# A change to a kernel

A Trainium2 kernel in raw Bass. Each change is traced through the code before it is run; then its result is given, and at the end why.

## The inputs

From the reference program:

~~~python
D_MODEL = 1024
BATCH = 1
SEQ = 256
DEPTH = 1
DEC_BATCH = 1
DEC_SEQ = 512
PAST_LEN = 128
GRID_W = 64
D_MIX = D_MODEL
D_ATTN = D_MIX // 2
D_CONV = D_MIX - D_ATTN
HEAD_DIM = 64
N_HEADS = D_ATTN // HEAD_DIM
NA_ROWS_MAX = 8
NA_COLS = 16
CONV_WIDTH = 31
N_GROUPS = 4
EXPERTS_PER_GROUP = 8
N_EXPERTS = N_GROUPS * EXPERTS_PER_GROUP
TOP_K = 2
D_EXPERT = D_MODEL // 2
MOE_BLOCK = 128
EPS = 1e-6
D_IN = 3 * D_ATTN + 2 * D_CONV
kernel_name = 'hymba_natten_conformer_hmoe_encoder'
_drawn_inputs = setup_inputs
def setup_inputs(seed: int = 0) -> dict:
    key = jax.random.key(seed)
    ks = jax.random.split(key, 24)
    f32 = jnp.float32
    nrm = lambda k, s, sc: jax.random.normal(k, s, f32) * sc
    return {
        'x_prompt': nrm(ks[0], (BATCH, SEQ, D_MODEL), 1.0),
        'x_sample': nrm(ks[1], (DEC_BATCH, DEC_SEQ, D_MODEL), 1.0),
        'norm1_g': 1.0 + nrm(ks[2], (DEPTH, D_MODEL), 0.02),
        'w_in': nrm(ks[3], (DEPTH, D_MODEL, D_IN), D_MODEL ** -0.5),
        'rpb': nrm(ks[4], (DEPTH, N_HEADS, 2 * NA_ROWS_MAX - 1, 2 * NA_COLS - 1), 0.1),
        'attn_out_g': 1.0 + nrm(ks[5], (DEPTH, D_ATTN), 0.02),
        'conv_w': nrm(ks[6], (DEPTH, CONV_WIDTH, D_CONV), CONV_WIDTH ** -0.5),
        'conv_b': nrm(ks[7], (DEPTH, D_CONV), 0.02),
        'conv_ln_g': 1.0 + nrm(ks[8], (DEPTH, D_CONV), 0.02),
        'conv_ln_b': nrm(ks[9], (DEPTH, D_CONV), 0.02),
        'conv_out_g': 1.0 + nrm(ks[10], (DEPTH, D_CONV), 0.02),
        'w_out': nrm(ks[11], (DEPTH, D_MIX, D_MODEL), D_MIX ** -0.5),
        'norm2_g': 1.0 + nrm(ks[12], (DEPTH, D_MODEL), 0.02),
        'w_group': nrm(ks[13], (DEPTH, D_MODEL, N_GROUPS), D_MODEL ** -0.5),
        'b_group': nrm(ks[14], (DEPTH, N_GROUPS), 0.01),
        'w_expert': nrm(ks[15], (DEPTH, N_GROUPS, D_MODEL, EXPERTS_PER_GROUP), D_MODEL ** -0.5),
        'b_expert': nrm(ks[16], (DEPTH, N_GROUPS, EXPERTS_PER_GROUP), 0.01),
        'w_e_gate': nrm(ks[17], (DEPTH, N_EXPERTS, D_MODEL, D_EXPERT), D_MODEL ** -0.5),
        'w_e_up': nrm(ks[18], (DEPTH, N_EXPERTS, D_MODEL, D_EXPERT), D_MODEL ** -0.5),
        'w_e_down': nrm(ks[19], (DEPTH, N_EXPERTS, D_EXPERT, D_MODEL), D_EXPERT ** -0.5),
        'final_g': 1.0 + nrm(ks[20], (D_MODEL,), 0.02),
    }
def setup_inputs(seed=0):
    import zlib
    import numpy as np
    out = dict(_drawn_inputs(seed))
    spreads = {}
    factors = {'conv_ln_g': 2.76,
     'conv_out_g': 2.671,
     'b_group': 15.766,
     'b_expert': 15.764,
     'final_g': 8.711,
     'attn_out_g': 4.898,
     'conv_ln_b': 5.516,
     'norm2_g': 3.916}
    for name, (base, spread) in spreads.items():
        noise = np.random.default_rng([zlib.crc32(name.encode()), seed]).standard_normal(out[name].shape)
        drawn = base * np.exp(spread * noise) if base else spread * noise
        out[name] = __import__('jax').numpy.asarray(drawn.astype(out[name].dtype))
    for name, factor in factors.items():
        out[name] = (out[name] * factor).astype(out[name].dtype)
    return out
~~~

## The kernel

This version passes the check below. Parts that the changes do not touch are left out, as marked.

~~~python
from contextlib import ExitStack
import numpy as np
import concourse.bass as bass
from concourse import mybir
ALU = mybir.AluOpType
ACT = mybir.ActivationFunctionType
F32 = mybir.dt.float32
F32R = mybir.dt.float32r
I32 = mybir.dt.int32
U32 = mybir.dt.uint32
AX = mybir.AxisListType
P = 128
D = 1024
KD = D // P
GRID = 64
LS, LP = 512, 256
T = LS + LP
NT = T // P
NTS = LS // P
RS, RP = LS // GRID, LP // GRID
H, DH = 8, 64
DA = H * DH
JC = (D - DA) // P
TAPS = 31
HALO = TAPS // 2
# ... lines 26 to 28 left out
E = G * EG
F = 512
KF = F // P
BLK = 64
MAXB = 2 * T // BLK + E
NR = G + E
MAXN = T // BLK
SLOTS8 = NT + 2
MAXPAIRS = (MAXB - 7) // 2
PLACES = [((0, 3, 1), E - 3, 1), ((8, 27, 3), 6, -1), ((9, 25, 3), 12, -1), ((7, 26, 3), 19, -1), ((3, 7, 1), 20, 1), ((27, 32, 1), 24, 1)]
AT_ONCE = 3
NB = MAXB + 2
SLOTS = 3
CONSTS = 16 + len(PLACES)
RPBW = 127
RPBROWS = 15
VARIANTS = [(RS, 16, 0, 0, 32), (RS, 16, 16, 8, 32), (RS, 16, 48, 32, 32), (RP, 32, 0, 0, 64), (RP, 32, 32, 0, 64)]
NV = len(VARIANTS)
VARIANT_OF = [0, 1, 1, 2, 3, 4]
# ... lines 48 to 54 left out
V_LG, V_LB, V_GO = V_CB + JC, V_CB + 2 * JC, V_CB + 3 * JC
NVEC = V_GO + KD
CHUNKS = [("conv", 0), ("conv", 1), ("v", 0), ("v", 1), ("qk", 0), ("conv", 2), ("qk", 1), ("qk", 2), ("conv", 3), ("qk", 3)]
# ... lines 58 to 62 left out
OUT_COLS = 512
# ... lines 64 to 67 left out
OUT_BANK = [(2, 3, 5, 6, 7)[s % 5] if s < HALF else (7, 2, 3)[s % 3] for s in range(len(OUT))]
# ... lines 69 to 72 left out
    (kind, i), sub = CHUNKS[run // 2], run % 2
# ... lines 74 to 89 left out
ENGINES = dict(PE="win ht sc tn va inv mean var rows ssc asum po tnh lgt",
# ... lines 91 to 100 left out
HANDOVER, LANDING, PATIENCE, SWITCH = 0.13, 2.0, dict(DVE=0.25), 1.3
def parts():
    work, before = {}, {}
    def add(name, after, cost=None):
        work[name] = (COST[name[0]] if cost is None else cost, {d for d in after if d is not None})
    def in_line(name, after, cost=None, line=None):
        key = line or name[0]
        add(name, list(after) + [before.get(key)], cost)
        before[key] = name
    groups = list(GROUP_AT)
    for n, (c, g) in enumerate(groups):
        kind, i = CHUNKS[c]
# ... lines 113 to 195 left out
        after = [("wlo", n)]
# ... lines 197 to 219 left out
def plan():
# ... lines 221 to 224 left out
    for name, (_, after) in work.items():
        for d in after:
            followers.setdefault(d, []).append(name)
    ready, free, over, order, table = {e: {} for e in ENGINES}, dict.fromkeys(ENGINES, 0.0), {}, [], None
    def release(name):
        engine, at = ENGINE[name[0]], 5.0 if name[0] == "strip" else 0.0
# ... lines 231 to 237 left out
    while len(order) < len(work):
        now, engine = min((max(free[e], min(waiting.values())), e) for e, waiting in ready.items() if waiting)
# ... lines 240 to 245 left out
        if needs and needs != table:
            cost, table = cost + SWITCH, needs
# ... lines 248 to 255 left out
    at, n = {}, 0
# ... lines 257 to 264 left out
def taken_out():
    out, copies = {}, 0
    for (c, g), n in GROUP_AT.items():
        kind, i = CHUNKS[c]
# ... lines 269 to 276 left out
def copies_after(kind, i):
    c = CHUNKS.index((kind, i))
    return TAKEN_OUT[GROUP_AT[c, groups_of(c) - 1]][1]
def run_freed(run):
    c, sub = divmod(run, 2)
    return GROUP_AT[c, NT - 1 if CHUNKS[c][0] == "v" else 2 * sub + 1] + 1
# ... lines 283 to 290 stand in the diff
            return x_s[0].rearrange("(r c) d -> c r d", c=GRID)[n * t:n * t + n]
        n = P // RP
        return x_p[0].rearrange("(r c) d -> c r d", c=GRID)[n * (t - NTS):n * (t - NTS) + n]
    with ExitStack() as ctx:
        def sb(name, shape, dt=F32):
            return ctx.enter_context(nc.sbuf_tensor(name, shape, dt))
# ... lines 297 to 320 left out
        MID = 2 * ZW + 2 * CW + JC * T + 4 * NV * 256
# ... lines 322 to 324 left out
        big = sb("big", [P, MID + NT * DA + 3 * D])
# ... lines 326 to 337 left out
        h2 = mid[:, 0:NT * D].rearrange("p (t d) -> p t d", t=NT)
        x2T = mid[:, NT * D:NT * D + 2 * D].rearrange("p (b k n) -> p b k n", b=2, k=KD)
        slot2_gu, slot2_dn = big[:, (NT + 2) * D:(NT + 2) * D + 2 * KD * F], big[:, 0:KF * D]
        gus = [slot0[:, 0:2 * KD * F], slot1[:, 0:2 * KD * F], slot2_gu]
        dns = [slot0[:, 2 * KD * F:], slot1[:, 2 * KD * F:], slot2_dn]
        gate_w = [g[:, 0:KD * F].rearrange("p (k f) -> p k f", k=KD) for g in gus]
        up_w = [g[:, KD * F:].rearrange("p (k f) -> p k f", k=KD) for g in gus]
        down_w = [d.rearrange("p (k d) -> p k d", k=KF) for d in dns]
        taken_at = [(slot2_gu if t < 4 else slot2_dn)[:, 2 * (t % 4) * D:2 * (t % 4 + 1) * D].rearrange("p (j d) -> p j d", j=2)
# ... lines 347 to 358 stand in the diff
        neg_s = scr[:, 0:512].rearrange("p (e n) -> p e n", e=2)
        prob = scr[:, 512:1536].rearrange("p (b e n) -> p b e n", b=2, e=2)
        probT = scr[:, 1536:2048].rearrange("p (e n) -> p e n", e=2)
        sig = scr[:, 2048:2048 + T]
# ... lines 363 to 369 stand in the diff
        n2_column = sb("n2_column", [P, KD])
        ident = sb("ident", [P, P])
# ... lines 372 to 400 left out
        before = after(SLOTS8 * E)
# ... lines 402 to 404 left out
        both = spare[:, 2 * NT * BLK:2 * NT * BLK + SLOTS8 * E]
# ... lines 406 to 412 left out
        dest = sb("dest", [P, 2, NT], U32)
        lane = sb("lane", [P, P]); tile_at = sb("tile_at", [P, NT]); block_row = sb("block_row", [P, NB]); token = sb("token", [P, 2 * NT])
        lane_of = sb("lane_of", [P, 2, NT], U32)
        in_block = sb("in_block", [P, 2, NT]); block_at = sb("block_at", [P, 2, NT])
        row_hot = spare[:, 0:2 * NT * BLK].rearrange("p (a n) -> p a n", n=BLK)
        block_hot = junk[:, 0:2 * NT * NB].rearrange("p (a n) -> p a n", n=NB)
# ... lines 419 to 428 stand in the diff
        even = sb("even", [1, MAXPAIRS]); cnt2 = sb("cnt2", [1, 2])
        table = sb("table", [1, 4 * E + 2], I32)
        ps = ctx.enter_context(nc.psum_tensor("ps", [P, 8, 512], F32))
# ... lines 432 to 439 left out
        consts = sem("consts")
# ... lines 441 to 444 left out
        bias_ready, zero_out, ssc_ready = sem("bias_ready"), sem("zero_out"), sem("ssc_ready")
# ... lines 446 to 460 left out
        sq2, root2, h2_ready, x2t_done, x2t_ready, lg_done = (
# ... lines 462 to 465 left out
        h2_out, onehot_ready, idx_ps, idx_ready, idx_copied = (
            sem("h2_out"), sem("onehot_ready"), sem("idx_ps"), sem("idx_ready"), sem("idx_copied"))
# ... lines 468 to 470 left out
        xt_ps, xt_ready, y_done, y_evac = sem("xt_ps"), sem("xt_ready"), sem("y_done"), sem("y_evac")
        xb_in, y_out = ([sem(f"{what}{q}") for q in range(2)] for what in ("xb_in", "y_out"))
        to_copied, gates_hot, gates_ps, gate_copied = (
# ... lines 474 to 478 left out
        taken_in = [sem(f"taken_in{t}") for t in range(NT)]
        stored_added, xf_done = sem("stored_added"), sem("xf_done")
        tokens_out, late_copied, late_ready, late_y, late_done = (
# ... lines 482 to 503 left out
        def _(sp):
# ... lines 505 to 540 left out
            def load_w_out(n):
                part, cols = n // 2, slice(n % 2 * OUT_COLS, (n % 2 + 1) * OUT_COLS)
# ... lines 543 to 575 left out
            def load_expert(i, s):
# ... lines 577 to 583 left out
                sp.wait_ge(y_done, end)
# ... lines 585 to 594 left out
            for l in early[1]:
                load(1, *l)
# ... lines 597 to 603 stand in the diff
                    if l not in early[e]:
                        load(e, *l)
            sp.dma_start(fin_g, bass.AP(final_g.tensor, 0, [[0, P], [1, D]])).then_inc(norms_in, 16)
            sp.wait_ge(h2_out, 32 * NT)
# ... lines 608 to 613 left out
            for place in range(E // SLOTS * SLOTS, E):
                load_expert(place // SLOTS, place % SLOTS)
# ... lines 616 to 625 stand in the diff
            sp.wait_ge(out_done, 16 * NT)
        @block.gpsimd
        def _(pool):
            n_link = [0]
            def link(ins):
                n_link[0] += 1
                ins.then_inc(pch, 1)
                pool.wait_ge(pch, n_link[0])
            link(nc.gpsimd.memset(ident[:], 0.0))
            link(nc.gpsimd.memset(tri[:], 0.0))
            nc.gpsimd.memset(half_neg[:], -0.5).then_inc(consts, 1)
            nc.gpsimd.affine_select(out=ident[:], in_=ident[:], compare_op=ALU.not_equal, fill=1.0, base=0,
                                    pattern=[[-1, P]], channel_multiplier=1).then_inc(consts, 1)
            nc.gpsimd.affine_select(out=tri[:], in_=tri[:], compare_op=ALU.is_ge, fill=1.0, base=0,
                                    pattern=[[-1, P]], channel_multiplier=1).then_inc(consts, 1)
            nc.gpsimd.memset(ones[:], 1.0).then_inc(consts, 1)
            nc.gpsimd.iota(w8[:], [[-1, EG]], base=EG, channel_multiplier=0,
                           allow_small_or_imprecise_dtypes=True).then_inc(consts, 1)
            nc.gpsimd.iota(w4[:], [[-1, G]], base=G, channel_multiplier=0,
                           allow_small_or_imprecise_dtypes=True).then_inc(consts, 1)
            link(nc.gpsimd.iota(thr[:], [[BLK, MAXN]], base=0, channel_multiplier=0, allow_small_or_imprecise_dtypes=True))
            nc.gpsimd.memset(thr[:, 0:1], -1.0).then_inc(consts, 1)
            link(nc.gpsimd.memset(again[:], 1.0))
            nc.gpsimd.memset(again[:].rearrange("p (e t) -> p e t", t=SLOTS8)[:, :, 0:1], 0.0).then_inc(consts, 1)
            nc.gpsimd.iota(even[:], [[2, MAXPAIRS]], base=8, channel_multiplier=0,
                           allow_small_or_imprecise_dtypes=True).then_inc(consts, 1)
            nc.gpsimd.iota(lane[:], [[1, P]], base=0, channel_multiplier=0,
# ... lines 653 to 659 stand in the diff
            nc.gpsimd.memset(onesr[:], 1.0).then_inc(consts, 1)
            link(nc.gpsimd.iota(key_first, [[-1, E]], base=0, channel_multiplier=0, allow_small_or_imprecise_dtypes=True))
            nc.gpsimd.iota(key_first[:, 0:AT_ONCE], [[-BLK * MAXB, AT_ONCE]], base=-BLK * MAXB, channel_multiplier=0,
                           allow_small_or_imprecise_dtypes=True).then_inc(consts, 1)
            for (first, end, step), rank, by in PLACES:
                nc.gpsimd.iota(rank_at[:, first:end:step], [[by, len(range(first, end, step))]], base=rank, channel_multiplier=0,
                               allow_small_or_imprecise_dtypes=True).then_inc(consts, 1)
            nc.gpsimd.memset(ends[:, 0:1], 0.0).then_inc(consts, 1)
            def root(out, in_, scale, ready, n):
                link(nc.gpsimd.tensor_scalar(out, in_, scale, EPS, ALU.mult, ALU.add))
                nc.gpsimd.tensor_tensor(out, out, half_neg[:, 0:n], ALU.pow).then_inc(ready, 1)
            pool.wait_ge(consts, 1)
# ... lines 672 to 675 left out
            for v, (R, nq, q0, k0, nk) in enumerate(VARIANTS):
                n = min(nk, 48 - k0)
                lo = mask[:, v, :].rearrange("p (r c) -> p r c", r=R)[:, :, 0:n]
                link(nc.gpsimd.affine_select(out=lo, in_=lo, compare_op=ALU.is_ge, fill=NEG,
                                             base=R * (k0 - q0 + 8) + R - 1, pattern=[[0, R], [R, n]],
                                             channel_multiplier=-1))
                s = max(0, 16 - k0)
                hi = mask[:, v, :].rearrange("p (r c) -> p r c", r=R)[:, :, s:]
                nc.gpsimd.affine_select(out=hi, in_=hi, compare_op=ALU.is_ge, fill=NEG,
                                        base=R * (q0 - k0 + 7 - s), pattern=[[0, R], [-R, nk - s]],
# ... lines 686 to 692 stand in the diff
                    zero_rows(ZERO_AFTER[tuple(a[:2])], GROUP_AT[tuple(a[:2])])
                elif what == "roota":
# ... lines 695 to 702 left out
                elif what == "root2":
                    t, = a
                    pool.wait_ge(sq2, t + 1)
                    root(r2[:, t:t + 1], ss2[:, t:t + 1], 1.0 / D, root2, 1)
            def load_rows(b, q):
                nc.gpsimd.tensor_copy(idx_of[q][:], idx[:, bass.ds(b, 1)]).then_inc(idx_copied, 1)
                pool.wait_ge(idx_copied, b - 1)
                pool.sem_inc(pool_passed, 1)
                fetch(q)
            def fetch(q):
# ... lines 713 to 730 stand in the diff
                pool.wait_ge(idx_ready, q + 1)
                fetch(q)
            pool.wait_ge(table_ready, 1)
            pairs = pool.value_load(table[0:1, 3 * E:3 * E + 1], min_val=(E - 7) // 2, max_val=MAXPAIRS)
            rest = pool.value_load(table[0:1, 3 * E + 1:3 * E + 2], min_val=2, max_val=3)
            pool.wait_ge(idx_ready, 3)
            pool.wait_ge(y_evac, 1)
# ... lines 738 to 750 left out
            pool.wait_ge(xb_copied, 2 * pairs + 3)
# ... lines 752 to 754 left out
            pool.wait_ge(xb_copied, 2 * pairs + 5)
# ... lines 756 to 758 left out
            store_rows(2 * pairs + 3, 1)
            with pool.Fori(1, rest) as j:
                pool.wait_ge(xb_copied, 2 * pairs + j + 5)
                load_rows(2 * pairs + j + 5, 0)
                store_rows(2 * pairs + j + 3, 0)
                gate_column(2 * pairs + j + 4, 0)
            gate_column(2 * pairs + rest + 4, 1)
# ... lines 766 to 781 stand in the diff
        @block.tensor
        def _(pe):
            pe.wait_ge(consts, CONSTS)
            def turn_h(t):
# ... lines 786 to 788 left out
                for k in range(KD):
                    mm = pe.transpose(ps[:, 2 + 2 * (t % 3) + k // 4, (k % 4) * P:(k % 4 + 1) * P],
                                      xs[:, t % 2, k * P:(k + 1) * P], ident[:])
                mm.then_inc(xps, 1)
            for t in range(4):
                turn_h(t)
            def win(c, g, q):
                kind, i = CHUNKS[c]
# ... lines 797 to 804 left out
                for k in range(q * KD // parts, (q + 1) * KD // parts):
                    for m, (hi_w, hi_h) in enumerate(HI_LO):
                        flags = dict(start=(k == 0 and m == 0), stop=(k == KD - 1 and m == 2))
                        if kind == "v":
                            mm = pe.matmul(ps[:, n % 2, 0:2 * P], hT[:, k // 4, hi_h, k % 4, g * P:(g + 1) * P],
                                           split_of(2 * c)[:, :, hi_w, k, :], **flags)
                        else:
                            sub, cols, size = columns(g)
                            mm = pe.matmul(ps[:, n % 2, 0:size], w_split[:, sub, hi_w, k, :], hT[:, k // 4, hi_h, k % 4, cols], **flags)
                if q == parts - 1:
                    mm.then_inc(win_done, 1)
            def scores(k):
# ... lines 817 to 821 left out
                for e in range(2):
                    half = slice(e * DH, (e + 1) * DH)
# ... lines 824 to 830 left out
            def turn(k):
# ... lines 832 to 834 left out
                for e in range(2):
                    for c in range(2):
                        mm = pe.transpose(ps[:, 4, (2 * e + c) * P:(2 * e + c + 1) * P], prob[:, k % 2, e, c * P:(c + 1) * P],
# ... lines 838 to 976 left out
            pe.matmul(ps[:, 3, E:2 * E], token[0:E, 0:1].to_broadcast([E, P]), at_place, start=True, stop=True).then_inc(order_ps, 1)
            stay_busy(14)
            for a in range(2 * NT):
                if a % NT == 0:
                    pe.wait_ge(onehot_ready, a // NT + 1)
                for half in range(2):
                    mm = pe.matmul(ps[half * BLK:(half + 1) * BLK, 5, 0:NB], row_hot[:, a, :], block_hot[:, a, :],
                                   start=(a == 0), stop=(a == 2 * NT - 1))
            mm.then_inc(idx_ps, 1)
            stay_busy(6)
            pe.wait_ge(gates_hot, 1)
            for a in range(2 * NT):
                for half in range(2):
                    mm = pe.matmul(ps[half * BLK:(half + 1) * BLK, 2, 0:NB], row_hot[:, a, :], block_hot[:, a, :],
                                   start=(a == 0), stop=(a == 2 * NT - 1))
# ... lines 992 to 1009 stand in the diff
                elif h:
                    mm.then_inc(gu_half, 1)
            def turn_hidden(b, h):
                pe.wait_ge(hb_ready[h], b + 1)
                pe.sem_inc(pe_passed, 1)
                for k in range(KF // 2):
                    mm = pe.transpose(ps[:, 5 * (1 - h), k * BLK:(k + 1) * BLK],
                                      hb[:, h * FH + k:(h + 1) * FH:2], ident[0:BLK, 0:BLK])
                mm.then_inc(ht_ps[h], 1)
            def expert_block(b, s, target):
                pe.wait_ge(xt_ready, b + 1)
                for q in range(2):
                    for h in range(2):
                        gate_up(s, target, q, h)
                turn_hidden(b, 0)
                pe.wait_ge(xb_copied, b + 2)
# ... lines 1026 to 1038 stand in the diff
            pe.wait_ge(xb_copied, 1)
            turn_rows()
            stay_busy(3)
            def expert(place, s, target):
                n = pe.value_load(table[0:1, bass.ds(place, 1)], min_val=1, max_val=MAXN)
                first = pe.value_load(table[0:1, bass.ds(place + E, 1)], min_val=0, max_val=MAXB - 1)
                with pe.Fori(0, n) as j:
                    expert_block(first + j, s, target)
            with pe.Fori(0, E // SLOTS) as i:
                for s in range(SLOTS):
                    expert(SLOTS * i + s, s, 16 * i + 16)
# ... lines 1050 to 1063 stand in the diff
                for j in stored:
                    for half in range(2):
                        cols = slice(half * 512, (half + 1) * 512)
                        mm = pe.matmul(ps[:, 6 * (t % 2) + half, :], ident[:], taken_at[t][:, j, cols],
                                       start=False, stop=(j == stored[-1]))
                mm.then_inc(late_done, 1)
        @block.scalar
        def _(act):
            def hi_of_run(run):
# ... lines 1073 to 1077 left out
                nc.scalar.activation(split_of(run)[:, run % 2, 0], w_raw[:, run % 2], ACT.Copy).then_inc(hi_done, 1)
# ... lines 1079 to 1104 left out
            def take_out(c, g):
                kind, i = CHUNKS[c]
                n = GROUP_AT[c, g]
                act.wait_ge(win_done, n + 1)
                if kind == "conv":
                    _, cols, size = columns(g)
# ... lines 1111 to 1113 left out
                elif kind == "qk":
                    sub, cols, size = columns(g)
# ... lines 1116 to 1238 left out
            nc.scalar.activation(row_tokens[:], ps[:, 5, 0:NB], ACT.Copy).then_inc(tokens_out, 1)
            act.wait_ge(table_ready, 1)
            pairs = act.value_load(table[0:1, 3 * E:3 * E + 1], min_val=(E - 7) // 2, max_val=MAXPAIRS)
            rest = act.value_load(table[0:1, 3 * E + 1:3 * E + 2], min_val=2, max_val=3)
            def expert_block(b, q, stored, evacuated=y_evac):
                for h in range(2):
                    act.wait_ge(gu_done[h], b + 1)
                    nc.scalar.activation(sG[:, h * FH:(h + 1) * FH], ps[0:BLK, 6 * h, 0:FH], ACT.Silu).then_inc(sg_ready[h], 1)
                act.wait_ge(ht_ps[0], b + 1)
                nc.scalar.activation(hbT[:, 0:KF // 2, :].rearrange("p k n -> p (k n)"), ps[:, 5, 0:KF // 2 * BLK],
                                     ACT.Copy).then_inc(ht_ready[0], 1)
                act.wait_ge(ht_ps[1], b + 1)
                nc.scalar.activation(hbT[:, KF // 2:, :].rearrange("p k n -> p (k n)"), ps[:, 0, 0:KF // 2 * BLK],
                                     ACT.Copy).then_inc(ht_ready[1], 1)
                act.wait_ge(y_done, b + 1)
# ... lines 1254 to 1260 stand in the diff
                for q in range(2):
                    expert_block(2 * i + (q + 2), q, i + 1)
            for q in range(2):
                expert_block(2 * pairs + (q + 2), q, pairs + 1)
            with act.Fori(1, rest) as j:
                expert_block(2 * pairs + j + 3, 0, pairs + j + 1)
            expert_block(2 * pairs + rest + 3, 0, pairs + rest + 1)
            expert_block(2 * pairs + rest + 4, 1, pairs + 2, late_y)
            for t in range(NT):
# ... lines 1270 to 1272 left out
                nc.scalar.activation(taken_at[t][:, 1, :], x[:, t, :], ACT.Square, accum_out=ssf[:, t:t + 1]).then_inc(sqf, 1)
        @block.vector
        def _(dve):
            n_link = [0]
            def link(ins):
                n_link[0] += 1
                ins.then_inc(dch, 1)
                dve.wait_ge(dch, n_link[0])
# ... lines 1281 to 1289 left out
            def lo_of_h(t):
                dve.wait_ge(hhi_done, t + 1)
                src = ps[:, 2 + 2 * (t % 3):4 + 2 * (t % 3), :].rearrange("p a (k n) -> p a k n", n=P)
                cols = slice(t * P, (t + 1) * P)
# ... lines 1294 to 1307 left out
            def glu(c, g):
# ... lines 1309 to 1312 left out
                at, R, n, cols = (HALO + LS + HALO, RP, LP, slice(LS, T)) if g % 2 else (HALO, RS, LS, slice(0, LS))
                nc.vector.tensor_tensor(zpad[:, i % 2, at:at + n].rearrange("p (r c) -> p c r", c=GRID),
                                        ps[:, g % 2, 0:n].rearrange("p (c r) -> p c r", r=R),
                                        sig[:, cols].rearrange("p (c r) -> p c r", r=R), ALU.mult).then_inc(z_done, 1)
                dve.wait_ge(z_done, m + 1)
            def bias_of(h):
# ... lines 1319 to 1324 stand in the diff
                ins.then_inc(bias_ready, 1)
            def tap(j, k):
                z = zpad[:, j % 2, k:k + CW]
                w = vec[:, V_CW + TAPS * j + k:V_CW + TAPS * j + k + 1]
                if k == 0:
                    link(nc.vector.tensor_scalar(conv[:, j % 2, :], z, w, vec[:, V_CB + j:V_CB + j + 1], ALU.mult, ALU.add))
# ... lines 1331 to 1389 left out
            def with_product(g):
                n, t = OUT[g]
                r, cols = (rc if n // 2 else ra), slice(n % 2 * OUT_COLS, (n % 2 + 1) * OUT_COLS)
# ... lines 1393 to 1401 left out
                nc.vector.scalar_tensor_tensor(x[:, t, cols], ps[:, OUT_BANK[g], :], r[:, t:t + 1], x[:, t, cols],
                                               ALU.mult, ALU.add).then_inc(x2_done, 1)
            def second_norm(t):
                if t == 0:
                    dve.wait_ge(norms_in, 16)
# ... lines 1407 to 1414 stand in the diff
                elif what == "lo" and a[0] >= 2:
                    lo_of_run(*a)
# ... lines 1417 to 1491 left out
            own = ident[0:E, 0:E]
# ... lines 1493 to 1525 left out
            for j in range(2):
                some = slice(j * NT, (j + 1) * NT)
                V.tensor_tensor(row_hot[:, some], lane[:, 0:BLK].unsqueeze(1).to_broadcast([P, NT, BLK]),
                                in_block[:, j].unsqueeze(2).to_broadcast([P, NT, BLK]), ALU.is_equal)
                link(V.tensor_tensor(block_hot[:, some], block_row[:].unsqueeze(1).to_broadcast([P, NT, NB]),
                                     block_at[:, j].unsqueeze(2).to_broadcast([P, NT, NB]), ALU.is_equal))
                V.tensor_tensor(block_hot[:, some], block_hot[:, some], token[:, some].unsqueeze(2).to_broadcast([P, NT, NB]),
                                ALU.mult).then_inc(onehot_ready, 1)
# ... lines 1534 to 1546 stand in the diff
            link(V.tensor_reduce(cnt2[:, 0:1], even[:], AX.X, ALU.add))
            link(V.scalar_tensor_tensor(cnt2[:, 1:2], cnt2[:, 0:1], -2.0, ends[0:1, E:], ALU.mult, ALU.add))
            link(V.tensor_scalar(cnt2[:, 1:2], cnt2[:, 1:2], -5.0, None, ALU.add))
            link(V.tensor_copy(table[0:1, 3 * E:3 * E + 2], cnt2[:]))
            V.tensor_copy(table[0:1, 2 * E:3 * E], ends[0:1, 1:]).then_inc(table_ready, 1)
            dve.wait_ge(table_ready, 1)
            pairs = dve.value_load(table[0:1, 3 * E:3 * E + 1], min_val=(E - 7) // 2, max_val=MAXPAIRS)
# ... lines 1554 to 1560 stand in the diff
                nc.vector.tensor_copy(xb, xb2[q]).then_inc(xb_copied, 1)
            def hidden(b):
                for h in range(2):
                    fs = slice(h * FH, (h + 1) * FH)
# ... lines 1565 to 1581 stand in the diff
                if j:
                    dve.wait_ge(stored_added, BY_VECTOR.index((t, 0)) + 1)
                nc.vector.tensor_tensor(x[:, t, :], x[:, t, :], taken_at[t][:, j, :], ALU.add).then_inc(stored_added, 1)
            dve.wait_ge(gates_ps, 1)
            dve.wait_ge(xb_in[0], 16)
            nc.vector.tensor_copy(xb, xb2[0]).then_inc(xb_copied, 1)
# ... lines 1588 to 1613 stand in the diff
                if added:
                    dve.wait_ge(stored_added, added[-1] + 1)
# ... lines 1616 to 1618 left out
            def last_norm(t):
                dve.wait_ge(rootf, t + 1)
                nc.vector.scalar_tensor_tensor(x[:, t, :], x[:, t, :], rf[:, t:t + 1], fin_g,
                                               ALU.mult, ALU.mult).then_inc(fin_done, 1)
# ... lines 1623 to 1662 left out
~~~

## The check

Each version is built for the chip and then run in the instruction-level simulator with its race detector on. The run must end, and the outputs must be finite and agree with the reference within bounds. A version can fail by a data race, a semaphore race, a deadlock, NaN or inf, wrong values, a read of memory that it has not written, or a refusal by the build. The simulator fills memory that was never written with NaN and refuses most reads of bytes that still belong to an earlier tile.

## Change 1, to the kernel above

~~~diff
--- before.py
+++ after.py
@@ -283,8 +283,9 @@
 def encoder(nc, x_prompt, x_sample, norm1, w_in, rpb, vectors, w_out, norm2, router_w, router_b,
             w_gate, w_up, w_down, final_g, y_prompt, y_sample):
     strips = nc.dram_tensor("strips", (H, STRIPS), F32, kind="Internal").ap()
-    h_rows = nc.dram_tensor("h_rows", (2 * T, D), F32, kind="Internal").ap()
-    results = nc.dram_tensor("results", (2 * T, D), F32, kind="Internal").ap()
+    h_rows = nc.dram_tensor("h_rows", (4 * T, D // 2), F32, kind="Internal").ap()
+    results = nc.dram_tensor("results", (4 * T, D // 2), F32, kind="Internal").ap()
+    h_whole, results_whole = (a.rearrange("(r s) d -> r (s d)", s=2) for a in (h_rows, results))
     def rows_of(x_p, x_s, t):
         if t < NTS:
             n = P // RS
@@ -347,12 +348,12 @@
                     for t in range(NT)]
         FH = F // 2
         o = KF * D
-        xb2 = [big[BLK * q:BLK * (q + 1), o:o + D] for q in range(2)]
-        xT = big[:, o + D:o + D + KD * BLK].rearrange("p (k n) -> p k n", k=KD)
+        HD = D // 2
+        xb2 = [big[:, o + HD * q:o + HD * (q + 1)] for q in range(2)]
+        xT = big[:, o + D:o + D + KD * BLK].rearrange("p (k s n) -> p k s n", k=KD // 2, s=2)
         sG = big[64:128, o + D + KD * BLK:o + D + KD * BLK + F]
         hb = big[0:BLK, o + D + KD * BLK:o + D + KD * BLK + F]
-        yb2 = [big[BLK * q:BLK * (q + 1), o + 2 * D:o + 3 * D] for q in range(2)]
-        y_both = big[:, o + 2 * D:o + 3 * D]
+        yb2 = [big[:, o + 2 * D + HD * q:o + 2 * D + HD * (q + 1)] for q in range(2)]
         hbT = big[:, o + 3 * D:o + 3 * D + KF * BLK].rearrange("p (k n) -> p k n", k=KF)
         xs = scr[:, 0:2 * D].rearrange("p (b d) -> p b d", b=2)
         junk = scr[:, 2 * D:3 * D]
@@ -363,7 +364,7 @@
         n2 = sb("n2", [P, D])
         fin_g = n2[:]
         spare = sb("spare", [P, D])
-        xb = spare[0:BLK, :]
+        xb = spare[:, 0:HD]
         vec = sb("vec", [P, NVEC])
         wr = sb("wr", [P, KD, NR])
         br = sb("br", [P, NR])
@@ -419,10 +420,11 @@
         late_hot = junk[:, 0:T].rearrange("p (t n) -> p t n", t=NT)
         row_tokens = sb("row_tokens", [P, NB]); late_token = sb("late_token", [P, 1]); late_over = sb("late_over", [P, 1])
         late_at = sb("late_at", [P, NT])
-        nobody = sb("nobody", [BLK, NB])
-        idx = sb("idx", [BLK, NB], U32)
-        idx_of = [sb(f"idx_of{q}", [BLK, 1], U32) for q in range(2)]
-        to_of = [sb(f"to_of{q}", [BLK, 1], U32) for q in range(2)]
+        nobody = sb("nobody", [P, NB])
+        idx = sb("idx", [P, NB], U32)
+        half_of = sb("half_of", [P, 1])
+        idx_of = [sb(f"idx_of{q}", [P, 1], U32) for q in range(2)]
+        to_of = [sb(f"to_of{q}", [P, 1], U32) for q in range(2)]
         row_gates = sb("row_gates", [P, NB])
         key_first, rank_at = row_gates[:, 0:E], row_tokens[:, 0:E]
         gate_of = [sb(f"gate_of{q}", [P, 1]) for q in range(2)]
@@ -597,7 +599,7 @@
             for t in range(NT):
                 sp.wait_ge(h2_ready, t + 1)
                 for j in range(2):
-                    sp.dma_start(h_rows[j * T + t * P:j * T + (t + 1) * P, :], h2[:, t, :]).then_inc(h2_out, 16)
+                    sp.dma_start(h_whole[j * T + t * P:j * T + (t + 1) * P, :], h2[:, t, :]).then_inc(h2_out, 16)
             sp.wait_ge(wout_done, NT * OUT_CHUNKS)
             for e in range(2):
                 for l in pieces[e]:
@@ -616,10 +618,10 @@
             pairs = sp.value_load(table[0:1, 3 * E:3 * E + 1], min_val=(E - 7) // 2, max_val=MAXPAIRS)
             rest = sp.value_load(table[0:1, 3 * E + 1:3 * E + 2], min_val=2, max_val=3)
             sp.wait_ge(y_out[1], 16 * (pairs + 2))
-            sp.wait_ge(y_out[0], 16 * (pairs + rest + 1))
+            sp.wait_ge(y_out[0], 16 * (pairs + rest + 2))
             for t in range(NT):
                 for j in range(2):
-                    sp.dma_start(taken_at[t][:, j, :], results[j * T + t * P:j * T + (t + 1) * P, :]).then_inc(taken_in[t], 16)
+                    sp.dma_start(taken_at[t][:, j, :], results_whole[j * T + t * P:j * T + (t + 1) * P, :]).then_inc(taken_in[t], 16)
             for t in range(NT):
                 sp.wait_ge(fin_done, t + 1)
                 sp.dma_start(rows_of(y_prompt, y_sample, t), x[:, t, :]).then_inc(out_done, 16)
@@ -653,7 +655,7 @@
                            allow_small_or_imprecise_dtypes=True).then_inc(consts, 1)
             nc.gpsimd.iota(block_row[:], [[BLK, NB]], base=0, channel_multiplier=0,
                            allow_small_or_imprecise_dtypes=True).then_inc(consts, 1)
-            nc.gpsimd.iota(token[:], [[P, 2 * NT]], base=1, channel_multiplier=1,
+            nc.gpsimd.iota(token[:], [[2 * P, 2 * NT]], base=1, channel_multiplier=2,
                            allow_small_or_imprecise_dtypes=True).then_inc(consts, 1)
             nc.gpsimd.iota(tile_at[:], [[P, NT]], base=1, channel_multiplier=0,
                            allow_small_or_imprecise_dtypes=True).then_inc(consts, 1)
@@ -686,7 +688,7 @@
                                         channel_multiplier=1).then_inc(consts, 1)
             def zero_rows(n, group):
                 pool.wait_ge(win_done, group + 1)
-                pool.dma_start(results[P * n:P * (n + 1), :], spare[:]).then_inc(zero_out, 16)
+                pool.dma_start(results_whole[P * n:P * (n + 1), :], spare[:]).then_inc(zero_out, 16)
             pool.wait_ge(xs_ready, NT)
             for what, *a in ORDER:
                 if what == "win" and a[2] == parts_of(*a[:2]) - 1 and tuple(a[:2]) in ZERO_AFTER:
@@ -713,18 +715,18 @@
                 pool.indirect_dma_start(
                     out=xb2[q], out_offset=None, in_=h_rows,
                     in_offset=bass.IndirectOffsetOnAxis(ap=idx_of[q][:], axis=0),
-                    bounds_check=2 * T - 1, oob_is_err=False).then_inc(xb_in[q], 16)
+                    bounds_check=4 * T - 1, oob_is_err=False).then_inc(xb_in[q], 16)
             def gate_column(b, q):
                 nc.gpsimd.tensor_copy(gate_of[q][:], row_gates[:, bass.ds(b, 1)]).then_inc(gate_copied, 1)
             def store_rows(b, q):
-                pool.wait_ge(y_evac, 2 * b + 3)
+                pool.wait_ge(y_evac, b + 2)
                 pool.sem_inc(pool_passed, 1)
                 nc.gpsimd.tensor_copy(to_of[q][:], idx[:, bass.ds(b, 1)]).then_inc(to_copied, 1)
                 pool.wait_ge(to_copied, b + 1)
                 pool.sem_inc(pool_passed, 1)
                 pool.indirect_dma_start(
                     out=results, out_offset=bass.IndirectOffsetOnAxis(ap=to_of[q][:], axis=0), in_=yb2[q], in_offset=None,
-                    bounds_check=2 * T - 1, oob_is_err=False).then_inc(y_out[q], 16)
+                    bounds_check=4 * T - 1, oob_is_err=False).then_inc(y_out[q], 16)
             pool.wait_ge(zero_out, 16 * ZERO_TILES)
             pool.wait_ge(h2_out, 32 * NT)
             for q in range(2):
@@ -766,16 +768,14 @@
             pool.wait_ge(tokens_out, 1)
             pool.wait_ge(xb_in[0], 16 * (pairs + rest) + 48)
             pool.sem_inc(pool_passed, 1)
+            nc.gpsimd.tensor_copy(late_token[:], row_tokens[:, bass.ds(2 * pairs + rest + 4, 1)]).then_inc(late_copied, 1)
+            store_rows(2 * pairs + rest + 3, 0)
             pool.wait_ge(gate_copied, 2 * pairs + rest + 5)
             pool.sem_inc(pool_passed, 1)
             pool.wait_ge(y_out[1], 16 * (pairs + 2))
-            pool.wait_ge(y_out[0], 16 * (pairs + rest + 1))
+            pool.wait_ge(y_out[0], 16 * (pairs + rest + 2))
             pool.sem_inc(pool_passed, 1)
-            for q in range(2):
-                half = slice(q * BLK, (q + 1) * BLK)
-                nc.gpsimd.tensor_copy(late_token[half], row_tokens[half, bass.ds(2 * pairs + rest + (q + 3), 1)]
-                                      ).then_inc(late_copied, 1)
-                pool.wait_ge(late_copied, q + 1)
+            pool.wait_ge(late_copied, 1)
             for t in range(NT):
                 pool.wait_ge(sqf, t + 1)
                 root(rf[:, t:t + 1], ssf[:, t:t + 1], 1.0 / D, rootf, 1)
@@ -992,18 +992,18 @@
             mm.then_inc(gates_ps, 1)
             stay_busy(4)
             def turn_rows():
-                for k in range(KD):
-                    mm = pe.transpose(ps[:, 4, k * BLK:(k + 1) * BLK], xb[:, k:D:KD], ident[0:BLK, 0:BLK])
+                for k in range(KD // 2):
+                    mm = pe.transpose(ps[:, 4, k * P:(k + 1) * P], xb[:, k * P:(k + 1) * P], ident[:])
                 mm.then_inc(xt_ps, 1)
             def gate_up(s, target, q, h):
                 fs = slice(h * FH, (h + 1) * FH)
                 for k in range(q * KD // 2, (q + 1) * KD // 2):
                     if h == 0 and k % (KD // 2) == 0:
                         pe.wait_ge(gate_in[s][q], target)
-                    pe.matmul(ps[0:BLK, 6 * h, 0:FH], xT[:, k, :], gate_w[s][:, k, fs], start=(k == 0), stop=(k == KD - 1))
+                    pe.matmul(ps[0:BLK, 6 * h, 0:FH], xT[:, k % (KD // 2), q, :], gate_w[s][:, k, fs], start=(k == 0), stop=(k == KD - 1))
                     if h == 0 and k % (KD // 2) == 0:
                         pe.wait_ge(up_in[s][q], target)
-                    mm = pe.matmul(ps[BLK:2 * BLK, 6 * h + 1, 0:FH], xT[:, k, :], up_w[s][:, k, fs],
+                    mm = pe.matmul(ps[BLK:2 * BLK, 6 * h + 1, 0:FH], xT[:, k % (KD // 2), q, :], up_w[s][:, k, fs],
                                    start=(k == 0), stop=(k == KD - 1))
                 if q:
                     mm.then_inc(gu_done[h], 1)
@@ -1026,13 +1026,13 @@
                 pe.sem_inc(pe_passed, 1)
                 turn_rows()
                 turn_hidden(b, 1)
-                pe.wait_ge(y_evac, 2 * b + 1)
+                pe.wait_ge(y_evac, b + 1)
                 for k in range(KF):
                     if k % (KF // 2) == 0:
                         pe.wait_ge(ht_ready[k // (KF // 2)], b + 1)
                         pe.wait_ge(dn_in[s][k // (KF // 2)], target)
                     pe.matmul(ps[0:BLK, 2, :], hbT[:, k, :], down_w[s][:, k, 0:512], start=(k == 0), stop=(k == KF - 1))
-                    mm = pe.matmul(ps[BLK:2 * BLK, 3, :], hbT[:, k, :], down_w[s][:, k, 512:1024],
+                    mm = pe.matmul(ps[BLK:2 * BLK, 2, :], hbT[:, k, :], down_w[s][:, k, 512:1024],
                                    start=(k == 0), stop=(k == KF - 1))
                 mm.then_inc(y_done, 1)
             pe.wait_ge(table_ready, 1)
@@ -1050,14 +1050,14 @@
             for place in range(E // SLOTS * SLOTS, E):
                 expert(place, place % SLOTS, 16 * (place // SLOTS + 1))
             pe.wait_ge(late_ready, 1)
-            pe.wait_ge(late_y, 2)
+            pe.wait_ge(late_y, 1)
             for t in range(NT):
                 if t >= 2:
                     pe.wait_ge(xf_done, t - 1)
                 stored = [j for j in range(2) if (t, j) not in BY_VECTOR]
                 for half in range(2):
-                    cols = slice(half * 512, (half + 1) * 512)
-                    mm = pe.matmul(ps[:, 6 * (t % 2) + half, :], late_hot[:, t, :], y_both[:, cols],
+                    own = slice(half * BLK, (half + 1) * BLK)
+                    mm = pe.matmul(ps[:, 6 * (t % 2) + half, :], late_hot[own, t, :], yb2[1][own, :],
                                    start=True, stop=(not stored))
                 if stored:
                     pe.wait_ge(taken_in[t], 32)
@@ -1254,7 +1254,7 @@
                 act.wait_ge(gate_copied, b + 1)
                 if stored is not None:
                     act.wait_ge(y_out[q], 16 * stored)
-                nc.scalar.activation(yb2[q][:, 0:512], ps[0:BLK, 2, :], ACT.Copy, scale=gate_of[q][0:BLK]).then_inc(evacuated, 1)
+                nc.scalar.activation(yb2[q], ps[:, 2, :], ACT.Copy, scale=gate_of[q][:]).then_inc(evacuated, 1)
             for q in range(2):
                 expert_block(q, q, None)
             with act.Fori(0, pairs) as i:
@@ -1319,6 +1319,7 @@
                 b = h % 4
                 if h == 0:
                     dve.wait_ge(consts, CONSTS + NV)
+                    link(nc.vector.tensor_scalar(half_of[:], token[:, 0:1], float(2 * BLK), -1.0, ALU.is_gt, ALU.add))
                 dve.wait_ge(raw_in[b], 16 * NV * (h // 4 + 1))
                 ins = nc.vector.tensor_tensor(bias[:, b].rearrange("p v n -> p (v n)"), bias[:, b].rearrange("p v n -> p (v n)"),
                                               mask.rearrange("p v n -> p (v n)"), ALU.add)
@@ -1407,8 +1408,9 @@
                     dve.wait_ge(small_in, 48)
                     link(nc.vector.tensor_tensor(wr[:], wr[:], n2_column[:].unsqueeze(2).to_broadcast([P, KD, NR]), ALU.mult))
                 dve.wait_ge(root2, t + 1)
-                nc.vector.scalar_tensor_tensor(h2[:, t, :], x[:, t, :], r2[:, t:t + 1], n2[:],
-                                               ALU.mult, ALU.mult).then_inc(h2_ready, 1)
+                nc.vector.scalar_tensor_tensor(h2[:, t, :].rearrange("n (k p) -> n p k", k=KD),
+                                               x[:, t, :].rearrange("n (p k) -> n p k", k=KD), r2[:, t:t + 1],
+                                               n2[:].rearrange("n (p k) -> n p k", k=KD), ALU.mult, ALU.mult).then_inc(h2_ready, 1)
             for what, *a in ORDER:
                 if what == "glu":
                     glu(*a)
@@ -1534,13 +1536,13 @@
             link(V.tensor_tensor(table[0:1, 0:E], ends[0:1, 1:], ends[0:1, 0:E], ALU.subtract))
             link(V.tensor_copy(table[0:1, E:2 * E], ends[0:1, 0:E]))
             dve.wait_ge(order_ps, 5)
-            link(V.tensor_scalar(table[0:1, 3 * E + 2:], ps[0:1, 3, E:2 * E], -1.0, None, ALU.add))
+            link(V.tensor_scalar(table[0:1, 3 * E + 2:], ps[0:1, 3, E:2 * E], -1.0, 0.5, ALU.add, ALU.mult))
             dve.wait_ge(idx_ps, 1)
-            link(V.tensor_scalar(nobody[:], ps[0:BLK, 5, 0:NB], 0.0, float(4 * T), ALU.is_equal, ALU.mult))
+            link(V.tensor_scalar(nobody[:], ps[:, 5, 0:NB], 0.0, float(8 * T), ALU.is_equal, ALU.mult))
             for q in range(2):
-                V.scalar_tensor_tensor(idx_of[q][:], nobody[:, q:q + 1], -1.0, ps[0:BLK, 5, q:q + 1], ALU.add, ALU.add
+                V.scalar_tensor_tensor(idx_of[q][:], nobody[:, q:q + 1], half_of[:], ps[:, 5, q:q + 1], ALU.add, ALU.add
                                        ).then_inc(idx_ready, 1)
-            V.scalar_tensor_tensor(idx[:], nobody[:], -1.0, ps[0:BLK, 5, 0:NB], ALU.add, ALU.add).then_inc(idx_ready, 1)
+            V.scalar_tensor_tensor(idx[:], nobody[:], half_of[:], ps[:, 5, 0:NB], ALU.add, ALU.add).then_inc(idx_ready, 1)
             V.scalar_tensor_tensor(block_hot, block_hot, 0.0, gates[:].rearrange("p j t -> p (j t)").unsqueeze(2).to_broadcast(
                 [P, 2 * NT, NB]), ALU.is_gt, ALU.mult).then_inc(gates_hot, 1)
             link(V.tensor_scalar(even[:], even[:], ends[0:1, E:], None, ALU.is_lt))
@@ -1554,7 +1556,7 @@
             rest = dve.value_load(table[0:1, 3 * E + 1:3 * E + 2], min_val=2, max_val=3)
             def rows_in(b):
                 dve.wait_ge(xt_ps, b + 1)
-                nc.vector.tensor_copy(xT.rearrange("p k n -> p (k n)"), ps[:, 4, :]).then_inc(xt_ready, 1)
+                nc.vector.tensor_copy(xT.rearrange("p k s n -> p (k s n)"), ps[:, 4, :]).then_inc(xt_ready, 1)
             def copy_rows(b, q, landed):
                 dve.wait_ge(xt_ps, b)
                 dve.wait_ge(xb_in[q], 16 * landed)
@@ -1565,17 +1567,9 @@
                     dve.wait_ge(sg_ready[h], b + 1)
                     nc.vector.tensor_tensor(hb[:, fs], ps[BLK:2 * BLK, 6 * h + 1, 0:FH], sG[:, fs],
                                             ALU.mult).then_inc(hb_ready[h], 1)
-            def result(b, q, stored, evacuated=y_evac):
-                dve.wait_ge(y_done, b + 1)
-                dve.wait_ge(gate_copied, b + 1)
-                if stored is not None:
-                    dve.wait_ge(y_out[q], 16 * stored)
-                nc.vector.tensor_scalar(yb2[q][:, 512:1024], ps[BLK:2 * BLK, 3, :], gate_of[q][BLK:2 * BLK], None,
-                                        ALU.mult).then_inc(evacuated, 1)
-            def expert_block(b, q, stored, next_q, landed):
+            def expert_block(b, next_q, landed):
                 hidden(b)
                 rows_in(b + 1)
-                result(b, q, stored)
                 copy_rows(b + 2, next_q, landed)
             def with_stored(t, j):
                 dve.wait_ge(taken_in[t], 32)
@@ -1588,26 +1582,26 @@
             rows_in(0)
             copy_rows(1, 1, 1)
             for q in range(2):
-                expert_block(q, q, None, q, 2)
+                expert_block(q, q, 2)
             with dve.Fori(0, pairs) as i:
                 for q in range(2):
-                    expert_block(2 * i + (q + 2), q, i + 1, q, i + 3)
+                    expert_block(2 * i + (q + 2), q, i + 3)
             for q in range(2):
-                expert_block(2 * pairs + (q + 2), q, pairs + 1, 0, pairs + (q + 3))
+                expert_block(2 * pairs + (q + 2), 0, pairs + (q + 3))
             with dve.Fori(1, rest) as j:
-                expert_block(2 * pairs + j + 3, 0, pairs + j + 1, 0, pairs + j + 4)
+                expert_block(2 * pairs + j + 3, 0, pairs + j + 4)
             last = 2 * pairs + rest + 4
-            expert_block(2 * pairs + rest + 3, 0, pairs + rest + 1, 0, pairs + rest + 3)
-            dve.wait_ge(late_copied, 2)
-            link(V.tensor_scalar(late_over[:], late_token[:], float(T), float(-T), ALU.is_gt, ALU.mult))
+            expert_block(2 * pairs + rest + 3, 0, pairs + rest + 3)
+            dve.wait_ge(late_copied, 1)
+            link(V.tensor_scalar(late_over[:], late_token[:], float(2 * T), float(-2 * T), ALU.is_gt, ALU.mult))
             link(V.tensor_tensor(late_token[:], late_token[:], late_over[:], ALU.add))
+            link(V.tensor_scalar(late_token[:], late_token[:], 0.5, 0.5, ALU.mult, ALU.add))
             link(V.tensor_tensor(late_at[:], late_token[:].to_broadcast([P, NT]), tile_at[:], ALU.subtract))
             V.tensor_tensor(late_hot, lane[:].unsqueeze(1).to_broadcast([P, NT, P]),
                             late_at[:].unsqueeze(2).to_broadcast([P, NT, P]), ALU.is_equal).then_inc(late_ready, 1)
             hidden(last)
             for t, j in SOON:
                 with_stored(t, j)
-            result(last, 1, pairs + 2, late_y)
             def with_late(t):
                 dve.wait_ge(late_done, t + 1)
                 added = [n for n, (tile, _) in enumerate(BY_VECTOR) if tile == t]
~~~

### Trace

1. Hunks in order:
- `h_rows`, `results` become (4T, 512), with whole-row views.
- `xb2`, `yb2`, `xb` become [128, 512]; `xT` becomes (k s n).
- `nobody`, `idx`, `idx_of`, `to_of` get 128 partitions; `half_of` is new.
- SP uses the whole-row views and waits for one more `y_out[0]`.
- `token` becomes 2·row+1; `zero_rows` and both bounds follow.
- `store_rows` waits `y_evac` at b+2; Pool's tail stores one more block and copies one `late_token`.
- PE: four 128×128 transposes, `xT[:, k % 4, q]`, both down products in bank 2, late matmuls over half the partitions.
- ACT evacuates all of bank 2.
- DVE: `half_of`, permuted `h2`, index arithmetic, `result` removed, late tokens rescaled.

2. Views. `"(r s) d -> r (s d)"` with s=2 merges adjacent 512-element rows, so whole row r is half-rows 2r and 2r+1. T=768: 3072 half-rows, 1536 whole rows. h2 writes j·768+t·128 up to 1536, which fits.

3. Indices. `token` is 1+2p+256a, at most 1+254+2816=3071. `half_of` is `(token[:,0:1] > 128) - 1`: p=63 gives 127, so -1; p=64 gives 129, so 0. An index is 2·row on partitions 0–63 and 2·row+1 on 64–127. An empty place gets 8T=6144 plus -1 or 0, above the bound 3071, so it is skipped. Are both partition halves of bank 5 written? The matmul with `ps[half * BLK:(half + 1) * BLK, 5, 0:NB]` writes both. The index instruction has one PSUM input, `nobody` in SBUF and a [P,1] scalar, which is legal. `half_of` is written after `consts` reaches CONSTS+NV, hence after the `token` iota, and `link` waits for it.

4. Does another reader of `token` still expect row+1? The place-order matmul sums 2e+1, and `-1.0, 0.5, ALU.add, ALU.mult` restores e. `block_hot > 0` for the gates needs only the sign. The late path is step 10. Lines 1493–1525 are left out.

5. Feature order. h2 column k·128+p now holds feature 8p+k. Half-row s holds k=4s..4s+3. Transpose k' puts feature 8p+4s+k' on partition p, column k'·128+64s+n. `gate_up` takes `xT[:, k % 4, q, :]` for k=4q+k'; the old `xb[:, k:D:KD]` also put feature 8p+k at (p,k). k=5 gives q=1, k'=1: feature 8p+5. The weights match. Would the router see permuted h2? `wr` is multiplied by `n2_column`, so its operand lacks the norm gain that h2 already contains; that points to x rather than h2, in agreement with the name `x2T`. The transpose line itself is left out.

6. Storage. With o=4096, the columns are xb2 4096–5120, xT 5120–5632, sG/hb to 6144, yb2 6144–7168, hbT 7168–7424; slot2_gu starts at 8192. The unions equal the old ranges. `xb` is columns 0–511 of `spare`, over `row_hot`; the first copy waits `gates_ps`, after the last `row_hot` matmul. The four transposes fill all 512 columns of bank 4, and `rows_in` reads exactly those. SBUF grows by one [P,1] tensor plus nothing for wider partitions, since fewer partitions already reserve the bytes on all 128.

7. Bank 2 with two interleaved groups, each with `start` at k=0. Does the second clear the first's bits? Outputs lie on partitions 0–63 and 64–127. The Trainium skill (PSUM — Partial Sum Buffer) states that a first matmul clears only the quadrants it writes, and that groups in different quadrants of one bank are independent. The sums survive. `y_done` sits on the later matmul, and matmuls complete in program order, so ACT's read of 128 partitions follows both.

8. `y_evac`. The old PE wait 2b+1 at b=0 implies one initial increment, as does Pool's `wait_ge(y_evac, 1)`. After block b the count is b+2. PE before block b needs b+1; b=0 needs 1, b=5 needs 6 (blocks 0–4). `store_rows(b)` needs b+2, met only after block b's evacuation. The last block goes to `late_y`, once; PE waits 1.

9. Tail counts, pairs=p, rest=r. Queue-1 stores are blocks 1,3,..,2p+3: p+2. Queue 0 had 0,2,..,2p+2 and 2p+4..2p+r+2: p+r+1; the added `store_rows(2p+r+3, 0)` makes p+r+2, as both waits say. Its `y_evac` wait is 2p+r+5, and block 2p+r+3 ends at exactly that. `to_copied` after store b is b+1, so this also fits. Is `to_of[0]` still being read by an earlier scatter? ACT waits `y_out[0]` at 16·(p+r+1), all earlier queue-0 scatters, before the evacuation Pool waits for. Could Pool's wait deadlock? The gate column of block 2p+r+3 was copied at j=r-1, the last load was issued at that same trip, and `late_token` is copied before the store. DVE's `late_copied` wait is thus met, and nothing on that block needs the later Pool lines.

10. Late block. Both halves of `late_token` hold 2·row+1 of the last block. Above 1536, 1536 is subtracted, then ×0.5+0.5 gives row+1; minus 1+128t leaves row-128t. An empty place gives 0.5, so never equal to a lane. Half 0 multiplies partitions 0–63 into column half 0, half 1 partitions 64–127 into half 1: yb2[1] holds just these. Two row tiles in one bank at once? They write banks 6·(t%2) and 6·(t%2)+1, different banks. The following `ident` matmuls use all 128 rows and are not the named case of two row tiles of one mode. `late_hot[own]` and `yb2[1][own]` start on the same partition, 0 or 64.

11. Removed `result`: waits on `y_done`, `gate_copied`, `y_out[q]`. Did these guard other DVE writes? `hidden(b+1)` overwrites `hb`, which `turn_hidden(b, 1)` reads. It waits `sg_ready[h]` at b+2, which follows `gu_done[h]` at b+2, a matmul after both `turn_hidden(b)` calls. `rows_in(b+1)` waits `xt_ps` b+2, after `gate_up(b)` in PE order. `copy_rows(b+2)` waits the same count. Gate and yb2 are now read or written by ACT, which keeps all three waits. The shortened calls keep `next_q` and `landed` value by value, including the repeated (…, 0, pairs+rest+3) that PE's last `turn_rows` needs.

12. `late_copied` comes earlier. Is `late_hot` written over something alive? `junk` last held `block_hot`, and DVE waited `gates_ps` before the first block. `taken_at` covers slot 2: each place has at least one block, so the last two blocks belong to places 30 and 31, slots 0 and 1. By the time SP's `y_out` waits pass, place 29 in slot 2 is finished. `late_token` is rewritten by DVE after the only Pool copy, and Pool never reads it again.

13. Empty gathered rows keep older bytes in xb2. The columns and partitions of the union are unchanged, so the old contents apply; their gate is a sum with no term, zero. The line that defines `mid` is left out, so finiteness rests on the same bytes being covered.

14. Weighing: no printed line produces a fault. The riskiest new access is the whole-bank read and store of yb2 under the halved `y_evac` counts, closed by `pool.wait_ge(y_evac, b + 2)` and PE's `b + 1`. Remaining risk lies in left-out readers of `token` or h2. The forecast is a pass.

Verdict before the run: it passes the check (chance of passing: 82 in 100).

### Result

The version passed the check. It also gave the right result on a Trainium2 chip.

## Why change 1 passed

A near version failed with a data race:

~~~text
RaceCondition: Serialization hazard (Pool instruction with Q7 core 4 writing SBUF partitions 64-79 then Pool instruction with Q7 core 0 writing SBUF partitions 64-79): the earlier instruction is Pool instruction #23 and engine Pool is only synchronized with Pool instructions through #16 when the current instruction issues; two Q7 cores both reading, or both writing, the same 16 SBUF partitions at the same time can corrupt data and hang the Pool engine (seen on trn2 hardware). Make the Pool engine wait for the earlier instruction's completion before it issues the current one.
Earlier instruction:
[cut]
~~~

From that version to this one:

~~~diff
--- before.py
+++ after.py
@@ -40,5 +40,5 @@
 NB = MAXB + 2
 SLOTS = 3
-CONSTS = 18 + len(PLACES)
+CONSTS = 16 + len(PLACES)
 RPBW = 127
 RPBROWS = 15
@@ -661,6 +661,4 @@
                            allow_small_or_imprecise_dtypes=True).then_inc(consts, 1)
             nc.gpsimd.memset(onesr[:], 1.0).then_inc(consts, 1)
-            for s in range(2):
-                nc.gpsimd.memset(half_of[s * BLK:(s + 1) * BLK], s - 1.0).then_inc(consts, 1)
             link(nc.gpsimd.iota(key_first, [[-1, E]], base=0, channel_multiplier=0, allow_small_or_imprecise_dtypes=True))
             nc.gpsimd.iota(key_first[:, 0:AT_ONCE], [[-BLK * MAXB, AT_ONCE]], base=-BLK * MAXB, channel_multiplier=0,
@@ -1322,4 +1320,5 @@
                 if h == 0:
                     dve.wait_ge(consts, CONSTS + NV)
+                    link(nc.vector.tensor_scalar(half_of[:], token[:, 0:1], float(2 * BLK), -1.0, ALU.is_gt, ALU.add))
                 dve.wait_ge(raw_in[b], 16 * NV * (h // 4 + 1))
                 ins = nc.vector.tensor_tensor(bias[:, b].rearrange("p v n -> p (v n)"), bias[:, b].rearrange("p v n -> p (v n)"),
~~~

The easiest place to break is the per-partition constant `half_of`, -1 on partitions 0–63 and 0 on 64–127. The near version built it on Pool with `nc.gpsimd.memset(half_of[s * BLK:(s + 1) * BLK], s - 1.0)` and no `link`. In a Pool compute instruction the cores count from the operand's start partition, so at s=1 core 0 writes partitions 64–79. A start-0 write over all partitions uses core 4 there. The message gives that pair and the rule: two Q7 cores both reading, or both writing, the same 16 partitions need a completion wait between them. Pool was synchronized only through #16. The later instruction is the s=1 memset: of the Pool lines that differ, only it puts core 0 on partitions 64–79. The message names the earlier one, #23, only by number; counting on from the last linked write before it, `again`, as #16, it is `nc.gpsimd.memset(onesr[:], 1.0)`.

The passing version computes the constant on Vector from `token[:, 0:1]`, after `dve.wait_ge(consts, CONSTS + NV)`, and `link` waits for it before any reader. `CONSTS` loses the two increments. The printed Pool compute operands now start at partition 0; the old `late_token[half]` pair, which had waits before and between its copies, became one full copy. The code settles the wait; the core rule is the message's. The pass and the chip run both gave right results.

The trace in hindsight. Step 3 decided the constant: 127 gives -1, 129 gives 0, written after `consts` and linked. The recounts hold: 3071 as largest index, p+2 and p+r+2 stores, y_evac b+2 after block b, last wait 2p+r+5. The trace did not ask which Q7 cores serve the new 128-partition Pool operands; they all start at 0. Steps 5 and 13 rested on left-out lines (the router's operand, the initial contents of `mid`); the pass settles both for this check. Step 8 inferred the initial `y_evac` increment from the old waits.

To carry over. When a Pool compute instruction is added on an operand starting above partition 0, work out which cores serve its partitions and check for a completion wait after any unsynchronized Pool access there by other cores that goes the same way (both reading, or both writing); otherwise see whether another engine builds the value.
